# A change to a kernel

A Trainium2 kernel in Tile. Each change is traced through the code before it is run; then its result is given, and at the end why.

## The reference

~~~python
import numpy as np
def setup_inputs():
    batch = 8
    seq_len = 2048
    n_heads = 8
    d_head = 64
    return {
        "x": np.random.randn(batch, seq_len, n_heads, d_head).astype(np.float32),
        "cos": np.random.randn(seq_len, d_head // 2).astype(np.float32),
        "sin": np.random.randn(seq_len, d_head // 2).astype(np.float32),
    }
def reference(x: np.ndarray, cos: np.ndarray, sin: np.ndarray) -> np.ndarray:
    x1 = x[..., : x.shape[-1] // 2]
    x2 = x[..., x.shape[-1] // 2 :]
    cos = cos[None, :, None, :]
    sin = sin[None, :, None, :]
    out1 = x1 * cos - x2 * sin
    out2 = x1 * sin + x2 * cos
    return np.concatenate([out1, out2], axis=-1)
import numpy as _np_drawn
_drawn = setup_inputs
def setup_inputs():
    _np_drawn.random.seed(90595198)
    return _drawn()
~~~

## The kernel

This version passes the check below.

~~~python
import dataclasses
from contextlib import ExitStack
import concourse.bass as bass
import concourse.tile as tile
from concourse import bass_utils, mybir
from concourse._compat import with_exitstack
@with_exitstack
def kernel_body(
    ctx: ExitStack,
    tc: tile.TileContext,
    x: bass.AP,
    cos: bass.AP,
    sin: bass.AP,
    out: bass.AP,
):
    nc = tc.nc
    keep = tc.keep_in_program_order
    f32 = mybir.dt.float32
    PSUM = bass.MemoryType.PSUM
    B, S, H, D = x.shape
    Dh = D // 2
    P = 128
    HD = H * D
    R = S // P
    ROW = R * HD
    UNIT = 4 * HD
    NBUF = 5
    C = 512
    last = B - 1
    xv = x.rearrange("b (q r) h d -> b q (r h d)", q=P)
    ov = out.rearrange("b (q r) h d -> b q (r h d)", q=P)
    cos_src = cos.rearrange("(q r) d -> q r d", q=P)
    sin_src = sin.rearrange("(q r) d -> q r d", q=P)
    pool = ctx.enter_context(tc.tile_pool(name="sb", bufs=1))
    psum = ctx.enter_context(tc.tile_pool(name="ps", bufs=1, space=PSUM))
    def sb(name, shape):
        return pool.tile([P] + shape, f32, tag=name, name=name)
    cos_sb = sb("cos_sb", [R, Dh])
    sin_sb = sb("sin_sb", [R, Dh])
    sgn = sb("sgn", [R, 2, Dh])
    eye = sb("eye", [P])
    neye = sb("neye", [P])
    xts = [sb(f"xt{i}", [ROW]) for i in range(NBUF)]
    RING = 18
    t2 = sb("t2", [RING * HD])
    t1 = psum.tile([P, 5 * HD], f32, tag="t1", name="t1")
    cos_ps = psum.tile([P, R, Dh], f32, tag="cp", name="cos_ps")
    sin_ps = psum.tile([P, R, Dh], f32, tag="sp", name="sin_ps")
    o = psum.tile([P, HD], f32, tag="o", name="o")
    class Count:
        def __init__(self, name):
            self.sem = nc.alloc_semaphore(name)
            self.n = 0
        def by(self, ins, n=1):
            ins.then_inc(self.sem, n)
            self.n += n
            return self, self.n
    def wait(engine, point):
        engine.wait_ge(point[0].sem, point[1])
    crit = tc.tile_critical(no_gpsimd_drain=True)
    crit.__enter__()
    dve, prod, mm, act = (Count(n) for n in ("dve", "prod", "mm", "act"))
    pairs = [Count(f"pair{i}") for i in range(5)]
    landed = {}
    stored = {}
    read = [None] * RING
    known = {}
    def need(engine, *points):
        for count, v in points:
            if v > known.get((engine, count), 0):
                known[(engine, count)] = v
                engine.wait_ge(count.sem, v)
    age = [0] * RING
    tiles = 0
    def place(n, late):
        nonlocal tiles
        at = min(range(RING - n + 1), key=lambda i: max(age[i : i + n]))
        tiles += 1
        age[at : at + n] = [tiles + late] * n
        before = {}
        for p in filter(None, read[at : at + n]):
            before[p[0]] = max(p[1], before.get(p[0], 0))
        return at, list(before.items())
    def load(b):
        parts = [(0, 5), (5, 5), (10, 6)] if b == 0 else [(0, R)]
        if b >= NBUF:
            for point in stored[b - NBUF]:
                wait(nc.sync, point)
        for lo, n in parts:
            cols = slice(lo * HD, (lo + n) * HD)
            ins = nc.sync.dma_start(out=xts[b % NBUF][:, cols], in_=xv[b, :, cols])
            point = Count(f"ld{b}_{lo}").by(ins, 16)
            for r in range(lo, lo + n):
                landed[(b, r)] = point
            if b == 0 and lo == 0:
                cos_in = Count("cos_in").by(nc.sync.dma_start(out=cos_sb, in_=cos_src), 16)
        return cos_in if b == 0 else None
    def store(b, lo, n, needs):
        engine = nc.sync if b == last else nc.scalar
        for point in needs:
            wait(engine, point)
        cols = slice(lo * HD, (lo + n) * HD)
        ins = engine.dma_start(out=ov[b, :, cols], in_=xts[b % NBUF][:, cols])
        stored.setdefault(b, []).append(Count(f"st{b}_{lo}").by(ins, 16))
    sin_in = Count("sin_in").by(nc.scalar.dma_start(out=sin_sb, in_=sin_src), 16)
    cos_in = load(0)
    for b in range(1, NBUF):
        load(b)
    need(nc.gpsimd, prod.by(nc.gpsimd.memset(eye, 0.0)))
    eye_done = prod.by(
        nc.gpsimd.affine_select(
            out=eye,
            in_=eye,
            compare_op=mybir.AluOpType.not_equal,
            fill=1.0,
            base=0,
            pattern=[[-1, P]],
            channel_multiplier=1,
        )
    )
    wait(nc.scalar, sin_in)
    nsin_done = act.by(nc.scalar.mul(sgn[:, :, 0, :], sin_sb, -1.0))
    wait(nc.scalar, cos_in)
    wait(nc.scalar, landed[(0, 0)])
    known[(nc.vector, landed[(0, 0)][0])] = 16
    cos_done = act.by(nc.scalar.copy(cos_ps, cos_sb))
    sgn_done = act.by(nc.scalar.copy(sgn[:, :, 1, :], sin_sb))
    sin_done = act.by(nc.scalar.copy(sin_ps, sin_sb))
    wait(nc.scalar, eye_done)
    neye_done = act.by(nc.scalar.mul(neye, eye, -1.0))
    def repeat(table, n):
        dims = [table.ap[0][:], table.ap[1][:], [0, n]] + [d[:] for d in table.ap[2:]]
        return dataclasses.replace(table, ap=dims)
    def region(b, lo, n):
        return xts[b % NBUF][:, lo * HD : (lo + n) * HD]
    def products(at, n):
        return t2[:, at * HD : (at + n) * HD]
    def sines(b, lo, n, count, late):
        at, before = place(n, late)
        xt = region(b, lo, n)
        need(nc.gpsimd, *before, landed[(b, lo)])
        if (b, lo) == (0, 0):
            xu = xt.rearrange("p (g u d) -> p g u d", u=2, d=Dh)
            tu = products(at, n).rearrange("p (g u d) -> p g u d", u=2, d=Dh)
            for u, tab in ((1, sin_sb), (0, sgn[:, :, 0, :])):
                need(nc.gpsimd, sin_in if u else nsin_done)
                done = count.by(
                    nc.gpsimd.tensor_mul(
                        out=tu[:, :, u, :].rearrange("p (r h) d -> p r h d", h=H),
                        in0=xu[:, :, 1 - u, :].rearrange("p (r h) d -> p r h d", h=H),
                        in1=repeat(tab[:, lo : lo + n, :], H),
                    )
                )
            need(nc.gpsimd, sgn_done)
            return at, done
        x5 = xt.rearrange("p (r h u d) -> p r h u d", r=n, h=H, u=2)
        swapped = dataclasses.replace(
            x5, offset=x5.offset + Dh, ap=[d[:] for d in x5.ap[:3]] + [[-Dh, 2], x5.ap[4][:]]
        )
        out = products(at, n).rearrange("p (r h u d) -> p r h u d", r=n, h=H, u=2)
        ins = nc.gpsimd.tensor_mul(out=out, in0=swapped, in1=repeat(sgn[:, lo : lo + n], H))
        return at, count.by(ins)
    def times(out, table, b, lo, n):
        return nc.vector.tensor_mul(
            out=out.rearrange("p (r k d) -> p r k d", r=n, d=Dh),
            in0=region(b, lo, n).rearrange("p (r k d) -> p r k d", r=n, d=Dh),
            in1=repeat(table[:, lo : lo + n, :], 2 * H),
        )
    t1_read = cos_done
    copied = neye_done
    turn = 0
    def on_vector(b, lo, n):
        nonlocal t1_read, turn
        pair = pairs[turn]
        turn = (turn + 1) % len(pairs)
        at, done = sines(b, lo, n, pair, 0)
        need(nc.vector, landed[(b, lo)], t1_read)
        wait(nc.vector, pair.by(times(t1[:, : n * HD], cos_ps, b, lo, n)))
        t1_read = dve.by(
            nc.vector.tensor_add(out=region(b, lo, n), in0=t1[:, : n * HD], in1=products(at, n))
        )
        read[at : at + n] = [t1_read] * n
        return t1_read
    def on_tensor(b, lo, n, crossed=False):
        nonlocal copied
        if crossed:
            at, before = place(n, n // 2)
            need(nc.vector, landed[(b, lo)], *before, sin_done)
            need(nc.vector, dve.by(times(products(at, n), sin_ps, b, lo, n)))
        else:
            at, made = sines(b, lo, n, prod, n // 2)
            need(nc.vector, made)
            known[(nc.vector, landed[(b, lo)][0])] = 16
        wait(nc.tensor, dve.by(times(region(b, lo, n), cos_ps, b, lo, n)))
        xt, prods = region(b, lo, n), products(at, n)
        if crossed:
            xu, tu = (a.rearrange("p (g u d) -> p g u d", u=2, d=Dh) for a in (xt, prods))
            groups = [slice(j * 2 * H, (j + 1) * 2 * H) for j in range(n // 2)]
            work = [(xu[:, g, u], tu[:, g, 1 - u], eye if u else neye) for g in groups for u in range(2)]
        else:
            cols = [slice(j * HD, (j + 1) * HD) for j in range(n)]
            work = [(xt[:, c], prods[:, c], eye) for c in cols]
        for xj, tj, sign in work:
            wait(nc.tensor, copied)
            nc.tensor.matmul(o, eye, xj, start=True, stop=False)
            summed = mm.by(nc.tensor.matmul(o, sign, tj, start=False, stop=True))
            wait(nc.scalar, summed)
            src = o.rearrange("p (g d) -> p g d", d=Dh) if crossed else o
            copied = act.by(nc.scalar.copy(xj, src))
            read[at : at + n] = [summed] * n
        return copied
    PLANS = (
        "A5 A5 B1 A5",
        "C6 A5 A5",
        "B1 A5 A5 A5",
        "C6 A5 A5",
        "B1 A5 A5 A5",
        "B6 A5 A5",
        "B1 A5 A5 A5",
        "A5 A5 A4 A2",
    )
    FIRST = [(0, 5), (5, 5), (10, 6)]
    LAST = [(0, 10), (10, 4), (14, 2)]
    wait(nc.tensor, eye_done)
    for b in range(B):
        plan, lo = [], 0
        for tile_ in PLANS[b].split():
            plan.append((tile_[0], lo, int(tile_[1])))
            lo += int(tile_[1])
        shares = {0: FIRST, last: LAST}.get(b, [(0, R)])
        done = {}
        for kind, lo, n in plan:
            point = on_vector(b, lo, n) if kind == "A" else on_tensor(b, lo, n, kind == "C")
            for r in range(lo, lo + n):
                done[r] = point
            while shares and all(r in done for r in range(shares[0][0], sum(shares[0]))):
                s0, sn = shares.pop(0)
                needs = {}
                for r in range(s0, s0 + sn):
                    count, v = done[r]
                    needs[count] = max(v, needs.get(count, 0))
                store(b, s0, sn, needs.items())
        if b + NBUF <= last:
            load(b + NBUF)
    for b in range(last + 1 - NBUF, B):
        for point in stored[b]:
            wait(nc.gpsimd, point)
    crit.__exit__(None, None, None)
_INS = ['x', 'cos', 'sin']
_OUTS = [((8, 2048, 8, 64), 'float32')]
def kernel(**inputs):
    import numpy as _np
    import concourse.bacc as _bacc
    import concourse.tile as _tile
    from concourse import mybir as _mybir
    from concourse.bass_utils import run_bass_kernel_spmd as _run
    nc = _bacc.Bacc("TRN2", target_bir_lowering=False, num_devices=1)
    arrays, args = {}, []
    for name in _INS:
        a = _np.ascontiguousarray(inputs[name])
        if a.dtype.kind in "iu":
            a = a.astype(_np.int64)
        arrays[f"in_{name}_dram"] = a
        args.append(nc.dram_tensor(f"in_{name}_dram", a.shape, _mybir.dt.from_np(a.dtype), kind="ExternalInput").ap())
    for i, (shape, dtype) in enumerate(_OUTS):
        dt = _mybir.dt.from_np(_np.dtype(dtype))
        args.append(nc.dram_tensor(f"out_{i}_dram", shape, dt, kind="ExternalOutput").ap())
    with _tile.TileContext(nc) as tc:
        kernel_body(tc, *args)
    r = _run(nc, [arrays], core_ids=[0])
    got = tuple(r.results[0][f"out_{i}_dram"] for i in range(len(_OUTS)))
    return got[0]
~~~

## The check

Each version is built for the chip and then run in the instruction-level simulator with its race detector on. The run must end, and the outputs must be finite and agree with the reference within bounds. A version can fail by a data race, a semaphore race, a deadlock, NaN or inf, wrong values, a read of memory that it has not written, or a refusal by the build. The simulator fills memory that was never written with NaN and refuses most reads of bytes that still belong to an earlier tile. Tile gives a tile its slot at its first write; tiles of one tag take their slots in the order in which the code first writes them, while other ready work may be reordered; a deadlock over slots is found when the kernel is built.

## Change 1, to the kernel above

~~~diff
--- before.py
+++ after.py
@@ -82,7 +82,7 @@
             before[p[0]] = max(p[1], before.get(p[0], 0))
         return at, list(before.items())
     def load(b):
-        parts = [(0, 5), (5, 5), (10, 6)] if b == 0 else [(0, R)]
+        parts = [(0, 4), (4, 4), (8, 8)] if b == 0 else [(0, R)]
         if b >= NBUF:
             for point in stored[b - NBUF]:
                 wait(nc.sync, point)
@@ -210,17 +210,18 @@
             read[at : at + n] = [summed] * n
         return copied
     PLANS = (
-        "A5 A5 B1 A5",
+        "A4 A4 A4 A4",
         "C6 A5 A5",
         "B1 A5 A5 A5",
         "C6 A5 A5",
         "B1 A5 A5 A5",
-        "B6 A5 A5",
+        "B4 A4 A4 A4",
         "B1 A5 A5 A5",
-        "A5 A5 A4 A2",
+        "A4 A4 A4 A4",
     )
-    FIRST = [(0, 5), (5, 5), (10, 6)]
-    LAST = [(0, 10), (10, 4), (14, 2)]
+    FIRST = [(0, 4), (4, 4), (8, 4), (12, 4)]
+    LAST = [(0, 8), (8, 4), (12, 4)]
+    VSLOT = 1
     wait(nc.tensor, eye_done)
     for b in range(B):
         plan, lo = [], 0
@@ -242,6 +243,12 @@
                 store(b, s0, sn, needs.items())
         if b + NBUF <= last:
             load(b + NBUF)
+    final = stored[last][-1][0].sem
+    for engine, slot in ((nc.vector, VSLOT), (nc.scalar, 0), (nc.gpsimd, 0)):
+        engine.addr_align(128, offset=slot)
+        engine.wait_ge(final, 1)
+        for _ in range(6):
+            engine.nop()
     for b in range(last + 1 - NBUF, B):
         for point in stored[b]:
             wait(nc.gpsimd, point)
~~~

### Trace

**Step 1. The hunks in order.**
- `load`: batch 0 arrives as (0,4), (4,4), (8,8), touching `xts[0]` and semaphores `ld0_0`, `ld0_4`, `ld0_8`.
- `PLANS`: batches 0 and 7 become four A4, and batch 5 becomes "B4 A4 A4 A4". This touches the ring placement in `t2`, the width used of `t1`, the `pairs` turns, and the counts `dve`, `prod`, `mm`, `act`.
- `FIRST`/`LAST`: batch 0 is stored in four parts and batch 7 as 8, 4, 4. `VSLOT = 1` is new.
- Tail: vector, scalar and gpsimd each get `addr_align`, a `wait_ge(final, 1)` and six nops, before gpsimd's final store waits.

**Step 2. Do loads, tiles and shares cover the same rows?**
Parts sum to 4+4+8 = 16. Tiles start at 0, 4, 8, 12. `landed[(b, r)] = point` is filled for every r, so row 8 and row 12 both hold `ld0_8`, which covers rows 8 to 15. Batch 5 sums to 4+12 = 16.
Shares: FIRST is 4·4 = 16 and LAST is 8+4+4 = 16. A share is stored once all its rows are in `done`, so share (0,8) of batch 7 issues after the second A4, with the larger `dve` value as its need. No tile reaches outside its load.

**Step 3. The first gpsimd product with n = 4.**
The region is 2048 elements. `"p (g u d)"` with u=2, d=32 gives g = 32, which splits into r=4, h=8. The table slice `tab[:, 0:4, :]` repeated 8 times is 4×8×32, matching. The waits are `landed[(0, 0)]`, `sin_in` and `nsin_done`, then `sgn_done` before any later product. Both ops increment `pair0`, and the vector multiply makes it 3; the vector waits for 3. Shapes and writers are in place.

**Step 4. Did the removed B1 of batch 0 carry a wait that later work used?**
B1 had set `known[(nc.vector, landed...)]`, issued `need(nc.vector, made)` and consumed `neye_done` on the tensor queue. Now the first tensor work is C6 of batch 1. It has `need(nc.vector, landed[(b, lo)], *before, sin_done)`. The tensor queue has `wait(nc.tensor, eye_done)` before the loop and `wait(nc.tensor, copied)` with `copied = neye_done` at the first matmul. The vector's `cos_ps` read is covered by `t1_read = cos_done` in the first A4. For (0,4) and (0,8) the vector waits on the loads itself through `need`. Nothing depended on B1.

**Step 5. Ring slots by hand.**
Batch 0: ages are all 0, so A4s go to 0-3, 4-7, 8-11, 12-15 with ages 1 to 4; slots 16 and 17 stay 0. `before` is empty each time. The adds give `dve` = 1, 2, 3, 4.
C6: the window at 0 has max age 2, so it takes 0-5, with ages 5+3 = 8. `before` is (dve,2); the vector already knows dve 3 from the `t1_read` of the fourth A4. The sine product is dve 5 and is waited for; the in-place cosine is dve 6 and the tensor waits for it.
Next A5: the window 6-10 has max age 3, so gpsimd waits for dve 3. The readers of slots 6, 7 (dve 2) and 8-10 (dve 3) are done.
Next A5: 11-15 has max age 4, so gpsimd waits for dve 4. 
`read[at : at + n]` is always filled before the next `place`, so any later slot's last reader is known.

**Step 6. Can smaller tiles let gpsimd run five turns ahead, so `pairs[k]` fills early?**
A wait on a pair would be falsely met if gpsimd's product k+5 incremented it before the vector's multiply k finished. Tiles of 4 put four in the ring, where A5 allowed three. Five consecutive A tiles take at least 20 rows, above `RING = 18`. So two of k..k+4 share a slot, and the later one waits for the last reader of that slot. That reader is add k or something later; a matmul reader stands behind a vector op issued after k. Add k follows the vector's own pair wait. Product k+5 comes after that on gpsimd, so the increments cannot mix. The last batches, all A4, keep the same sum of 20.

**Step 7. Batch 5, B4.**
`sines(..., prod, 2)` yields one `prod` increment; only gpsimd increments `prod`. The vector needs `made`, which follows gpsimd's wait for the load, so the `known` entry is sound. The tensor loop runs 4 columns of 512, each one bank in `o`: first matmul `start=True`, second accumulates, scalar copies after `summed`, and the next start waits for `copied`. One group is open at a time, and TensorE never meets ScalarE in that bank.

**Step 8. PSUM and vector operands.**
`t1[:, : 4 * HD]` is 8 KiB, four of its five banks. Multiply takes SBUF and `cos_ps`; add takes `t1` and SBUF, so one PSUM input each. The multiply's t1 write waits for the previous add. Widths shrink only.

**Step 9. Stores and buffer reuse.**
`stored[0]` holds four points, and `load(5)` waits for all four before rewriting `xts[0]`. Scalar's extra store waits only for a `dve` value, and batch 0's vector work needs no scalar work later than the setup copies. `load(7)` is issued on sync after batch 2, ahead of batch 7's stores. No cycle appears.

**Step 10. Tail: is `wait_ge(final, 1)` a fault?**
`final` is the semaphore of store (12,4), incremented only by that DMA, to 16. The Trainium skill's DMA page says an intermediate value does not tell which bytes have landed. What is read on the strength of it? Only nops follow on vector and scalar. Gpsimd goes on to `wait(nc.gpsimd, point)`, which for every store is the full 16, the last included. So the partial value protects nothing. Every partial increment comes from one DMA, not from different producers; a detector that split them could object, which leaves some doubt.

**Step 11. Can the tail hang or be cleared under a waiter?**
The final store is on sync and waits for a vector add issued before the vector's tail wait. The earlier batches' scalar work and gpsimd's products also precede their own tail waits. Each queue can reach 1. No clear is printed; what follows `crit.__exit__` is not shown. `addr_align(128, offset=slot)` touches no tile and its body is not printed, so its legality is an open point.

**Step 12. Weighing.**
No data fault was found. The riskiest new access is gpsimd's product running further ahead with A4 tiles, closed by `need(nc.gpsimd, *before, landed[(b, lo)])` with a ring of 18. The remaining doubts are the wait for 1 on a DMA semaphore and the unseen `addr_align`. The forecast is a pass.

Verdict before the run: it passes the check (chance of passing: 76 in 100).

### Result

The version failed with a semaphore race.

~~~text
SemaphoreRace: Activation (I-461) waits for semaphore $133 st7_12 >= 1, which can be met part-way through SP (I-420) (incremented it to 16): on hardware the wait may pass before all of it has landed.
~~~

## Trying a fix

Activation, the scalar queue, waits in I-461 for st7_12, semaphore $133, to reach 1. SP's I-420, the sync queue's DMA for share (12, 4) of batch 7, is its only incrementer and brings it to 16. That total counts pieces of one DMA that land separately, so a count of 1 can be met part-way. The new line `engine.wait_ge(final, 1)` sets this off. Step 10 named the partial value but excused it because only nops follow; the check judges the wait itself. The repair must ask for the whole count, 16. The same line serves nc.vector and nc.gpsimd, so one edit mends all three waits; the later full waits stand on gpsimd alone and cannot mend scalar's or vector's. The alignment, nops and tiling can stay.

~~~diff
--- before.py
+++ after.py
@@ -247,5 +247,5 @@
     for engine, slot in ((nc.vector, VSLOT), (nc.scalar, 0), (nc.gpsimd, 0)):
         engine.addr_align(128, offset=slot)
-        engine.wait_ge(final, 1)
+        engine.wait_ge(final, 16)
         for _ in range(6):
             engine.nop()
~~~

All three tail waits now ask for the full 16 that the one DMA on st7_12 supplies, so none can be met part-way. No deadlock is expected: the sync queue's last store needs only a vector add issued before vector's own tail wait, and its loads need earlier stores. The remaining risk is a fault hidden behind this message, in the ring with tiles of 4 or at the exit from the critical section; steps 5 and 6 hold on the ring. Chance of passing: 92 in 100.

The patched version passed the check.

The run confirms the threshold of 16: with that line alone patched, the check passes, though the patched version was not run on a chip. The fault is cured, because the full count needs every increment of the last store. What is given up is the early release: the nops on all three queues now stand behind the whole store, though gpsimd waited for the full count after its nops anyway. The pass does not prove the new tiling and stores hunk by hunk.

## Why change 1 failed

The deciding rule is in the Trainium skill's DMA page: a DMA is split over up to 16 engines, each posts +1 as its own part lands, and only the full 16 means that all data landed. Here the store from a tile of 128 partitions uses all 16, so a threshold of 1 can be met after one engine.

Before the change, each wait on a DMA took its threshold from the point that `.by(ins, 16)` returned, through `wait` or `need`. The tail went round that: it took only the semaphore with `[0].sem` and wrote its own literal beside it.

On a chip no output should suffer: only `engine.nop()` follows on vector and scalar, and gpsimd goes on to wait for 16 on every store of the last batches. The objection is the checker's, judged from the printed code and not run on a chip.

The trace in hindsight. Step 10 reached the right line and closed it wrongly. It stated that an intermediate value does not tell which bytes have landed, and then reasoned "So the partial value protects nothing" and "Every partial increment comes from one DMA, not from different producers".

The first remark is about harm to data, not about whether the wait is ambiguous. The second is true of the DMA but false of the producers: one DMA's increments come from as many as 16 engines that finish independently. The check's semaphore race covers that case, so a harmless wait still fails it. The patched version, which differs only in the threshold, passed.

Step 12 carried the point only as a doubt and put an unseen `addr_align` beside it. The patched version keeps `addr_align` and the nops, so neither was the fault.

The ring slots and `dve` values of step 5, the lower bound of 20 against 18 in step 6 and the four banks of `t1` in step 8 hold. Two side remarks are false, without effect on the result. In step 6 only batch 7 of the last batches is all A4, and its four tiles with the A5 before them sum to 21, not 20. In step 8 the widths do not only shrink: the last A2 of batch 7 becomes A4, which still fits `t1`.

To carry over. When a change adds a wait on a DMA's semaphore, see that its threshold counts each DMA in full, in this kernel 16 for each one. A value that can be met part-way through a DMA fails this check as a semaphore race even where only nops follow the wait.
